# A change to a kernel

A Trainium2 kernel in raw Bass. Each change is traced through the code before it is run; then its result is given, and at the end why.

## The inputs

From the reference program:

~~~python
D_MODEL = 1024
BATCH = 1
SEQ = 256
DEPTH = 2
M_HEADS = 4
M_HEAD_DIM = 256
M_WIDTH = M_HEADS * M_HEAD_DIM
M_CHUNK = 128
CONV_WIDTH = 5
ATT_SLOTS = 8
ATT_HEAD_DIM = 64
ATT_PATTERNS = ((128, 1), (512, 4), (2048, 16))
N_PATTERNS = 3
ATT_HEADS = ATT_SLOTS * N_PATTERNS
ATT_WIDTH = ATT_HEADS * ATT_HEAD_DIM
ATT_OUT = ATT_SLOTS * ATT_HEAD_DIM
D_FF = -(-8 * D_MODEL // (3 * 256)) * 256
DN_ALPHA = (2 * DEPTH) ** 0.25
DN_BETA = (8 * DEPTH) ** -0.25
LN_EPS = 1e-5
NEG = -1e30
IN_SECTIONS = (2 * M_WIDTH, M_WIDTH, M_WIDTH, 4 * M_HEADS, 3 * ATT_WIDTH, 2 * D_MODEL)
N_IN = sum(IN_SECTIONS)
SSM_HEAD_DIM = 64
SSM_HEADS = D_MODEL // SSM_HEAD_DIM
SSM_WIDTH = SSM_HEADS * SSM_HEAD_DIM
SSM_GROUPS = 2
SSM_STATE = 128
SSM_CONV = 7
SSM_CHUNK = 128
ATTN_HEAD_DIM = 64
ATTN_HEADS = D_MODEL // ATTN_HEAD_DIM
ATTN_KV_HEADS = ATTN_HEADS // 4
ATTN_WIDTH = ATTN_HEADS * ATTN_HEAD_DIM
KV_WIDTH = ATTN_KV_HEADS * ATTN_HEAD_DIM
WINDOW = 128
ATTN_BLOCK = 128
def setup_inputs(seed=0):
    out = dict(first_inputs(seed))
    for name, value in second_inputs(seed + 1).items():
        if name != "x":
            out[name + "_2"] = value
    return out
def setup_inputs(seed=0):
    import zlib
    import numpy as np
    out = dict(_drawn_inputs(seed))
    spreads = {}
    factors = {'conv_w': 3.649,
     'conv_b': 64.0,
     'gn_w': 32.603,
     'b_ada': 3.549,
     'conv_b_2': 3.745,
     'attn_sink_2': 8.0,
     'ffn_conv_b_2': 8.0}
    for name, (base, spread) in spreads.items():
        noise = np.random.default_rng([zlib.crc32(name.encode()), seed]).standard_normal(out[name].shape)
        drawn = base * np.exp(spread * noise) if base else spread * noise
        out[name] = __import__('jax').numpy.asarray(drawn.astype(out[name].dtype))
    for name, factor in factors.items():
        out[name] = (out[name] * factor).astype(out[name].dtype)
    return out
~~~

## The kernel

This version passes the check below. Parts that the changes do not touch are left out, as marked.

~~~python
from contextlib import ExitStack
import math
import numpy as np
import concourse.bass as bass
from concourse import mybir
F32 = mybir.dt.float32
F32R = mybir.dt.float32r
ACT = mybir.ActivationFunctionType
ALU = mybir.AluOpType
AX = mybir.AxisListType.X
P = 128
T = 256
TT = T // P
D = 1024
KT = D // P
DEPTH = 2
# ... lines 17 to 20 left out
FP = FT // 2
# ... lines 22 to 30 left out
SPLIT = 2
HALF = CHUNK // 2
AHEAD = SPLIT
KB = 1024
# ... lines 35 to 40 stand in the diff
V_GN = V_CB + 2 * KT
V_LN1G, V_LN1B, V_LN2G, V_LN2B = (V_GN + KT * n for n in range(1, 5))
V_QS = V_LN2B + KT
V_END = V_QS + NPAT * SLOTS // 2
# ... lines 45 to 48 left out
def due(chunks, step):
    def until(n):
        return n + (AHEAD - 1 if chunks[n][0] in PROMPT else AHEAD) if n >= 0 else AHEAD - 1
    n = chunks.index(step)
    return range(until(n - 1) + 1, until(n) + 1)
def interleave(cover, steps):
    out, done = [], 0
    for n, c in enumerate(cover):
        out.append(c)
        want = (n + 1) * len(steps) // len(cover)
        out += steps[done:want]
        done = want
    return out
# ... lines 62 to 65 left out
def plan_first():
# ... lines 67 to 69 left out
        for slot, kind in ((0, "ml_scores"), (1, "ml_weigh"), (2, "ml_values"), (3, "ml_centre"), (5, "ml_turn")):
# ... lines 71 to 74 left out
    plan = [("u", 0)]
# ... lines 76 to 122 left out
def first_block(nc, ctx, A, hT, k):
    def sb(name, shape, dtype=F32):
        return ctx.enter_context(nc.sbuf_tensor(name, shape, dtype))
    def sem(name):
        return ctx.enter_context(nc.semaphore(name))
    ones_d, ident, eps, one = k["ones_d"], k["ident"], k["eps"], k["one"]
    vsum = k["vsum"]
    PB, MB = k["PB"], k["MB"]
# ... lines 131 to 146 left out
    def column(name, shape, at):
        return nc.alloc_sbuf_tensor_at(name, shape, F32, offset=k["ones1_at"] + at)
# ... lines 149 to 162 left out
    def place(name, shape, at, dtype=F32):
        shift = 0 if at < 60 else 128 if name.startswith("uP") else 512 if at >= 76 else 0
        return nc.alloc_sbuf_tensor_at(name, shape, dtype, offset=area + at * KB + shift)
# ... lines 166 to 186 left out
    W = place("W", [P, 2, 3 * T], 76)
# ... lines 188 to 190 left out
    S = place("S", [P, 2, 2, 2 * T], 76)
# ... lines 192 to 196 left out
    sq = place("sq", [P, KT, T], 92)
# ... lines 198 to 202 left out
    s_used = sem("weights_used")
# ... lines 204 to 275 left out
        kind, N = step
        return kind, N, *divmod(N, COUNT1[kind])
    def held(l, i):
        step = ("w2", FP * l - 1) if i == 0 else ("wo", 4 * l + 3)
# ... lines 280 to 283 left out
        return (kind, N) in HELD1 or kind == "wa" and N % 4 == 3
# ... lines 285 to 292 left out
        kind, N, l, i = local(step)
# ... lines 294 to 304 left out
    def subtract(eng, step, half):
# ... lines 306 to 310 left out
    PIECES = [(0, 0, 0, T), (0, 1, P, T), (1, 0, 0, P), (1, 1, 0, T)]
    PLACE = [0, T, T + P, 2 * T]
# ... lines 313 to 338 left out
    k.update(place=place, cen=cen, sq=sq, rstd=rstd, lnv=lnv, fold=fold, vecs=vecs, zc=zc, await_raw=await_raw,
             load_raw=load_raw, load_gates=load_gates, round_first=round_first, rest_first=rest_first,
             modulations=(s_ada, len(ADAS)), products=(s_used, 2 * len(MAIN1)), last_var=(s_var, 2 * DEPTH),
             s_scaled=s_scaled, turned=(s_hm, MH * DEPTH))
# ... lines 343 to 357 left out
    def tensor(pe):
        def split(step, half):
            pe.wait_ge(s_lo_dve, rests(step, half))
            return part(w_hi, step, half), part(w_lo, step, half)
# ... lines 362 to 371 left out
        def project(step, x, parts=None):
# ... lines 373 to 381 left out
        def project_first(step, x, ready, idle=0):
# ... lines 383 to 406 left out
        def attention_scores(l, n):
            pair, j = divmod(n, 2)
# ... lines 409 to 431 left out
        def attention_values(l, n):
            pair, j = divmod(n, 2)
# ... lines 434 to 449 left out
        for step in PLAN1:
# ... lines 451 to 597 left out
    def scalar(act):
# ... lines 599 to 606 left out
        def round_weights(n, halves=(0, 1)):
            if n >= len(MAIN1):
                return
            step = MAIN1[n]
            c = CHUNKS1.index(step)
            act.wait_ge(s_landed[c % RING], 16 * (c // RING + 1))
            for half in halves:
                if n >= SPLIT:
                    act.wait_ge(s_used, 2 * (n - SPLIT) + half + 1)
                act.activation(part(w_hi, step, half), raw_half(step, half), ACT.Copy).then_inc(s_hi, 1)
        for step in PLAN1:
# ... lines 618 to 720 left out
            elif kind == "att_v":
                pair, j = divmod(i, 2)
# ... lines 723 to 762 left out
    def vector(dve):
# ... lines 764 to 784 left out
        def rest_weights(n, halves=(0, 1)):
            if n < len(MAIN1):
                first = CHUNKS1.index(MAIN1[n - 1]) + 1 if n else 0
                for c in range(first, CHUNKS1.index(MAIN1[n])) if 1 in halves else ():
                    modulate(CHUNKS1[c])
                for half in halves:
                    subtract(dve, MAIN1[n], half)
# ... lines 792 to 800 left out
        for step in PLAN1:
# ... lines 802 to 842 left out
            elif kind == "gate_rows":
# ... lines 844 to 851 left out
                dve.tensor_tensor(gsrc[:], gate[:, 0::2, :], fcum[:], ALU.subtract).then_inc(s_rows, 1)
# ... lines 853 to 857 left out
                dve.tensor_tensor(rows[:, :, 1, :], rows[:, :, 0, :], fcum[:], ALU.subtract).then_inc(s_rows, 1)
# ... lines 859 to 893 left out
            elif kind == "ml_centre":
# ... lines 895 to 915 left out
                for tt in range(TT):
                    ins = dve.scalar_tensor_tensor(out=htok[:, N % 2, tt, :], in0=MB[2 + tt][:, 0:MD],
                                                   scalar=scale[:, tt, 0:1], in1=htok[:, N % 2, tt, :],
                                                   op0=ALU.mult, op1=ALU.add).then_inc(s_mcen, 1)
# ... lines 920 to 922 left out
            elif kind in ("o_take", "gbr_take"):
# ... lines 924 to 926 left out
                if kind == "o_take":
                    dve.wait_ge(s_hm, N + 1)
                    dve.scalar_tensor_tensor(out=hm[:, 2 * i:2 * i + 2, :], in0=th[:], scalar=1.0,
                                             in1=hm[:, 2 * i:2 * i + 2, :], op0=ALU.add, op1=ALU.mult).then_inc(s_hp, 1)
                    dve.wait_ge(s_hp, N + 1)
                else:
                    dve.tensor_scalar(gab[:, 2 * i:2 * i + 2, :], th[:], 1.0, 0.5, ALU.add, ALU.mult).then_inc(s_thu, 1)
# ... lines 934 to 941 left out
            elif kind == "att_s":
                b = i % 2
                pair, j = divmod(i, 2)
# ... lines 945 to 964 left out
            elif kind == "att_v":
                pair, j = divmod(i, 2)
                dve.wait_ge(s_oh, N + 1)
                hi, lo = (o[:, pair, :].rearrange("p (a j b) -> p j a b", j=2, b=2)[:, j] for o in (o_hi, o_lo))
                dve.tensor_tensor(lo, MB[2][:, 0:P].rearrange("p (a b) -> p a b", b=2), hi.bitcast(F32),
                                  ALU.subtract).then_inc(s_o, 1)
# ... lines 971 to 974 left out
            elif kind == "wb" and i == 0:
# ... lines 976 to 984 left out
                dve.tensor_tensor(mix_lo[:, 0:4, :], mix[:, 0:4, :], mix_hi[:, 0:4, :].bitcast(F32),
                                  ALU.subtract).then_inc(s_ml, 1)
# ... lines 987 to 993 left out
            elif kind == "wa":
                b = result(step)
                pair = slice(2 * i, 2 * i + 2)
                link(dve.tensor_tensor(sth[i % 2][:], halves(PB[b][:]), gab[:, pair, :], ALU.mult))
                dve.tensor_tensor(mix[:, pair, :], mix[:, pair, :], sth[i % 2][:], ALU.add).then_inc(s_mix, 1)
                dve.wait_ge(s_mix, 6 * l + 3 + i)
                dve.wait_ge(s_mh, 3 * l + i)
                dve.tensor_tensor(mix_lo[:, pair, :], mix[:, pair, :], mix_hi[:, pair, :].bitcast(F32),
                                  ALU.subtract).then_inc(s_ml, 1)
# ... lines 1003 to 1005 left out
            elif kind == "wo":
                b = result(step)
                for half in range(2):
                    kt = 2 * i + half
                    dve.scalar_tensor_tensor(out=hT[:, kt, :], in0=PB[b][:, half * T:(half + 1) * T],
                                             scalar=mod[:, 2 * KT + kt:2 * KT + kt + 1], in1=hT[:, kt, :],
                                             op0=ALU.mult, op1=ALU.add).then_inc(s_pre, 1)
                dve.wait_ge(s_pre, 16 * l + 2 * i + 2)
            elif kind == "ln":
                if i == 1:
                    for kt in range(KT):
# ... lines 1017 to 1020 left out
                        dve.scalar_tensor_tensor(out=hT[:, kt, :], in0=MB[kt // 2][:, kt % 2 * T:(kt % 2 + 1) * T],
                                                 scalar=mod[:, 5 * KT + kt:5 * KT + kt + 1], in1=hT[:, kt, :],
                                                 op0=ALU.mult, op1=ALU.add).then_inc(s_pre, 1)
                    dve.wait_ge(s_pre, 16 * l + 2 * KT)
                dve.wait_ge(s_mean, N + 1)
                for n in range(4):
                    part = slice(2 * n, 2 * n + 2)
                    mean = NB[i][0][:, 0:T].rearrange("p (o t) -> p o t", o=1).to_broadcast([P, 2, T])
                    dve.tensor_tensor(cen[:, part, :], hT[:, part, :], mean, ALU.subtract).then_inc(s_cen, 1)
# ... lines 1030 to 1050 left out
            elif kind == "w3":
# ... lines 1052 to 1058 left out
                dve.tensor_tensor(hid_lo[:, 2 * i:2 * i + 2, :], hf[:], hid_hi[:, 2 * i:2 * i + 2, :].bitcast(F32),
                                  ALU.subtract).then_inc(s_hid, 1)
# ... lines 1061 to 1071 left out
SH, SP, SG, SN = 16, 64, 2, 128
TAPS2, TAPS_FF = 7, 3
XBC = 12
# ... lines 1075 to 1081 left out
V2_D = V2_CB + XBC
V2_SN = V2_D + KT
V2_N2 = V2_SN + KT
V2_FW = V2_N2 + KT
V2_FB = V2_FW + TAPS_FF * FT
# ... lines 1087 to 1105 stand in the diff
            plan += [("wg", i), ("wu", i)]
        if i >= 1:
            plan += [("wd", i - 1)]
    return plan + [("add", 0)]
WEIGHTED2 = ("xbc", "ak2", "av2", "aq2", "z", "wo2", "wg", "wu", "wd")
PLAN2 = [(kind, COUNT2[kind] * l + i) for l in range(DEPTH) for kind, i in plan_second()]
CHUNKS2 = [s for s in PLAN2 if s[0] in WEIGHTED2]
MAIN2 = [s for s in CHUNKS2 if s[0] != "xbc"]
HELD2 = [("wd", FP * l + FP - 1) for l in range(DEPTH - 1)]
ROTATED2 = [s for s in PLAN2 if s[0] in WEIGHTED2 and s[0] not in ("wo2", "wd") or s[0] in ("group_norm", "rms") and s[1] % 2 == 0]
ROTATED2.append(("rms", 2 * DEPTH))
RAW0 = len(CHUNKS1) % RING
ENDS = {"hi": 2 * len(MAIN1), "lo_dve": 2 * len(MAIN1), "used": 2 * len(MAIN1), "u": 16 * DEPTH, "uf": 16 * DEPTH,
        "uh": 16 * DEPTH, "hid": DEPTH * FP, "hidh": DEPTH * FP, "hf": DEPTH * FP, "th": DEPTH * FP, "zc": 8 * DEPTH,
        "cacc": 8 * DEPTH, "asc": 2 * SLOTS * DEPTH, "am": SLOTS * DEPTH, "ae": SLOTS * DEPTH, "an": SLOTS * DEPTH, "at": 2 * SLOTS * DEPTH, "pt": 2 * SLOTS * DEPTH, "av": 2 * SLOTS * DEPTH,
        "o": SLOTS * DEPTH, "oh": SLOTS * DEPTH, "var": 2 * DEPTH, "rstd": 2 * DEPTH, "small": 32, "one": DEPTH,
        "gw_hi": DEPTH, "gw_lo": DEPTH, "pre": 16 * DEPTH}
# ... lines 1123 to 1127 left out
def second_block(nc, ctx, A, hT, k):
    def sb(name, shape, dtype=F32):
        at = free[0]
        free[0] = at + -(-4 * math.prod(shape[1:]) // 32) * 32
        return nc.alloc_sbuf_tensor_at(name, shape, dtype, offset=at)
    def parked(name, shape):
        at = spare[0]
        spare[0] = at + -(-4 * math.prod(shape[1:]) // 32) * 32
        return nc.alloc_sbuf_tensor_at(name, shape, F32, offset=at)
    def sem(name):
        return ctx.enter_context(nc.semaphore(name))
    ones_d, ones_g, ident, eps, one = k["ones_d"], k["ones_m"], k["ident"], k["eps2"], k["one"]
    free, spare = [k["base"]], [k["cact_at"]]
    PB, MB = k["PB"], k["MB"]
    raw, w_hi, w_lo, u_hi, u_lo, weights_at = (k[n] for n in ("raw", "w_hi", "w_lo", "u_hi", "u_lo", "weights_at"))
    vec = parked("vec2", [P, DEPTH, V2_END])
    wdt = parked("wdt", [P, DEPTH, KT, 2 * SH])
    alog = parked("alog", [SH, DEPTH, 2])
    bdt = parked("bdt", [2 * SH, DEPTH])
# ... lines 1147 to 1153 stand in the diff
    zc = sb("zc2", [P, 2, 2, T + 2 * pad])
    zf = sb("zf", [P, 2, 2, T + 2 * padf])
    cacc = sb("cacc2", [P, 2, T])
    cth = sb("cth2", [P, 2, T])
    aexp = sb("aexp", [SH, 2])
    cols = nc.alloc_sbuf_tensor_at("cols", [P, 2, TT, 2, SH], F32, offset=k["ones1_at"])
    band = sb("band", [P, AH, 3 * P])
    mx = sb("mx2", [P, ABUF, 2, 2])
# ... lines 1162 to 1168 stand in the diff
    xbc = place("xbc", [P, XBC, T], 0)
# ... lines 1170 to 1183 stand in the diff
    kT = place("kT2", [P, KV, T], 74)
    vA = place("vA2", [P, TT, KV * 64], 78)
    sq = place("sq2", [P, KT, T], 0)
    grs = place("grs", [P, SG, T], 8)
# ... lines 1188 to 1191 left out
    S = place("S2", [P, ABUF, 2, 2, T], 12)
# ... lines 1193 to 1200 left out
     s_at, s_pt, s_av, s_o, s_oh, s_var, s_rstd, s_small, s_landed, s_dve, s_act, s_one16, s_dw_hi, s_dw_lo, s_x) = (
# ... lines 1202 to 1217 left out
    s_ach = sem("decay_rows_rounded")
    s_acl = sem("decay_rows_rest")
# ... lines 1220 to 1223 left out
    s_cbm = sem("cb_masked")
    s_xt = sem("x_turned")
    s_xtok = sem("x_tokens_ready")
    s_bc = sem("decay_spread")
    s_ex = sem("decay_exponents_ready")
    s_ee = sem("decay_exps_ready")
    s_w = sem("ssd_weights_ready")
    s_y = sem("ssd_values_done")
    s_yT = sem("ssd_output_ready")
    s_zth = sem("z_tanh_ready")
    s_zs = sem("z_silu_ready")
    s_yg = sem("ssd_gated")
    s_ysq = sem("ssd_squares_ready")
# ... lines 1237 to 1241 left out
    s_q = sem("queries_ready")
# ... lines 1243 to 1245 left out
    PIECES = [(0, 0, 0, T), (0, 1, P, T), (1, 0, 0, P), (1, 1, 0, T)]
    PLACE = [0, T, T + P, 2 * T]
    def local(step):
        kind, N = step
        return kind, N, *divmod(N, COUNT2[kind])
    def held(l, i):
        return due(CHUNKS2, ("wd", FP * l - 1)) if i == 0 else [CHUNKS2.index(("wu", FP * l))]
    def rounded_at(step):
        later = [("wu", FP * l) for l in range(DEPTH)]
        return [n for n in due(CHUNKS2, step) if n < len(CHUNKS2) and step not in HELD2 and CHUNKS2[n] not in later]
    def column(l, at):
        return vec[:, l, at:at + 1]
    def done(step):
        return 2 * CHUNKS2.index(step) + 2
    def rests(step, half):
        return 2 * MAIN2.index(step) + half + 1
    def raw_half(step, half):
        return raw[:, slot2(CHUNKS2.index(step)), half * HALF:(half + 1) * HALF]
    def part(w, step, half):
        return w[:, MAIN2.index(step) % SPLIT, half * HALF:(half + 1) * HALF]
    def subtract(eng, step, half):
        eng.wait_ge(s_hi, ENDS["hi"] + 2 * MAIN2.index(step) + half + 1)
        eng.tensor_tensor(part(w_lo, step, half), raw_half(step, half), part(w_hi, step, half).bitcast(F32),
                          ALU.subtract).then_inc(s_lo_dve, 1)
# ... lines 1270 to 1272 left out
        kind, N, l, i = local(step)
# ... lines 1274 to 1277 left out
    def sync(sp):
# ... lines 1279 to 1284 left out
        for c in range(len(CHUNKS2)):
# ... lines 1286 to 1297 left out
            if CHUNKS2[c][0] == "wg" and CHUNKS2[c][1] in [FP * l + 2 for l in range(DEPTH - 1)]:
                sp.wait_ge(s_o, ENDS["o"] + SH // 2 * (CHUNKS2[c][1] // FP + 1))
# ... lines 1300 to 1304 left out
    def tensor(pe):
        def split(step, half):
            pe.wait_ge(s_lo_dve, ENDS["lo_dve"] + rests(step, half))
            return part(w_hi, step, half), part(w_lo, step, half)
# ... lines 1309 to 1361 left out
        def accumulate(step, banks, x, tile, first, last, halves=(0, 1)):
# ... lines 1363 to 1385 left out
        def sum_squares(out, norm, pair):
            pe.wait_ge(s_sq, 4 * (norm - 1) + pair + 1)
# ... lines 1388 to 1390 left out
        def attention_scores(l, n):
            kv, j = divmod(n, 2)
            U = PAIRS * l + n
            if n == 0:
                pe.wait_ge(s_q, 4 * l + 4)
# ... lines 1396 to 1406 left out
        def attention_turn(l, n):
            U = PAIRS * l + n
            pe.wait_ge(s_an, ENDS["an"] + U + 1)
            if n == 0:
                pe.wait_ge(s_yrs, SG * l + SG)
# ... lines 1412 to 1430 left out
        for step in PLAN2:
# ... lines 1432 to 1476 left out
            elif kind == "cb":
                pe.wait_ge(s_xbc, 6 * l + 2)
                for g in range(SG):
                    for s in range(TT):
                        m = pe.matmul(MB[g][:, s * T:(s + 1) * T], xbc[:, KT + g, s * P:(s + 1) * P],
                                      xbc[:, KT + SG + g, :], start=True, stop=True)
                m.then_inc(s_cb, 1)
            elif kind == "x_turn":
# ... lines 1485 to 1487 left out
                if i >= 2:
                    pe.wait_ge(s_xtok, N - 1)
                tt, t0 = i // 2, i % 2 * 4
# ... lines 1491 to 1517 stand in the diff
                if N == 0:
                    pe.wait_ge(s_const, 5)
                for n in range(4):
                    m = pe.matmul(out[:, 0:T], ones_g[:], sq[:, 4 * i + n, :], start=n == 0, stop=n == 3)
# ... lines 1522 to 1528 stand in the diff
            elif kind == "att2_v":
                attention_values(l, i)
            elif kind in ("wo2", "wo2_rest"):
                if kind == "wo2" and i < 4:
                    pe.wait_ge(s_yn, 4 * l + i + 1)
                if kind == "wo2" and i >= 4:
                    pe.wait_ge(s_o, ENDS["o"] + KT * l + 2 * (i - 4) + 2)
                if i == 7:
                    accumulate_last(step, PB, (o_hi, o_lo), 2 * (i % 4), 2 * l + 1)
                else:
                    accumulate(("wo2", N), PB, (y_hi, y_lo) if i < 4 else (o_hi, o_lo), 2 * (i % 4), i == 0, False,
                               (0,) if kind == "wo2" else (1,))
# ... lines 1541 to 1550 left out
    def scalar(act):
# ... lines 1552 to 1559 left out
        def round_weights(n, halves=(0, 1)):
            if n >= len(CHUNKS2) or CHUNKS2[n] not in MAIN2:
                return
            act.wait_ge(s_landed[slot2(n)], landed2(n))
            main = MAIN2.index(CHUNKS2[n])
            for half in halves:
                if main >= SPLIT:
                    act.wait_ge(s_used, ENDS["used"] + done(MAIN2[main - SPLIT]) - 1 + half)
                else:
                    act.wait_ge(*k["products"])
                act.activation(part(w_hi, CHUNKS2[n], half), raw_half(CHUNKS2[n], half), ACT.Copy).then_inc(s_hi, 1)
# ... lines 1571 to 1576 left out
        for step in PLAN2:
# ... lines 1578 to 1581 left out
            if kind == "rms":
                act.preload_act_table_set(LOG_EXP)
                if N == 0:
                    shift = k["vecs"][:, DEPTH - 1, V_LN2B:V_LN2B + KT]
                    for kt in range(KT):
                        act.wait_ge(k["s_scaled"], kt + 1)
                        act.activation(sqn[:, kt, :], k["cen"][:, kt, :], ACT.Square, bias=shift[:, kt:kt + 1]).then_inc(s_sq0, 1)
                for n in range(4) if N else ():
                    act.wait_ge(s_x, ENDS["pre"] + 4 * (N - 1) + n + 1)
                    act.activation(sqn[:, 2 * n:2 * n + 2, :], hT[:, 2 * n:2 * n + 2, :], ACT.Square).then_inc(s_sq, 1)
                for n in held(l, i) if N else ():
                    round_weights(n, (0,))
# ... lines 1594 to 1596 left out
                act.activation(rstd[:], lnv[:], ACT.Exp, scale=-0.5).then_inc(s_rstd, 1)
                for n in range(4):
                    act.wait_ge(s_uf, ENDS["uf"] + 8 * N + 2 * n + 2)
                    act.activation(u_hi[:, 2 * n:2 * n + 2, :], uf[:, 2 * n:2 * n + 2, :], ACT.Copy)\
                       .then_inc(s_uh, 2)
                for n in held(l, i) if N else ():
# ... lines 1603 to 1609 stand in the diff
                act.wait_ge(s_dtb, l + 1)
                for d in range(2):
                    act.dma_start(dtr[:, d, :], dflat[SH * d:SH * (d + 1), :]).then_inc(s_dtd, 16)
            elif kind == "dt_rows":
                act.wait_ge(s_dtd, 32 * l + 32)
                act.preload_act_table_set(LOG_EXP)
                link(act.activation(aexp[:], alog[:, l], ACT.Exp))
                link(act.activation(spl[:], dtr[:], ACT.Abs))
                link(act.activation(spl[:], spl[:], ACT.Exp, scale=-1.0))
                act.activation(spl[:], spl[:], ACT.Ln, bias=one[0:SH, :]).then_inc(s_sp, 1)
            elif kind == "xbc":
                b, n = result(step), 6 * l + XBC_ORDER.index(i)
                if n >= 2:
                    act.wait_ge(s_xbc, n - 1)
                centre_tap(sth[n % 2], b, l, V2_CW + pad * XBC + 2 * i, V2_CB + 2 * i)
                act.activation(zc[:, n % 2, :, pad:pad + T], halves(PB[b][:]), ACT.Copy).then_inc(s_zc, 1)
                act.wait_ge(s_cacc, ENDS["cacc"] + n + 1)
                act.activation(xbc[:, 2 * i:2 * i + 2, :], sth[n % 2][:], ACT.Silu).then_inc(s_xbc, 1)
            elif kind == "ak2":
                b = result(step)
                act.wait_ge(s_cbm, l + 1)
                for half in range(2):
                    for lo in (0, 64):
                        ins = act.activation(kT[lo:lo + 64, half::2, :], halves(PB[b][64 * half:64 * half + 64, :]),
                                             ACT.Copy)
                ins.then_inc(s_k, 1)
            elif kind == "av2":
                b = result(step)
                act.activation(vA[:], halves(PB[b][:]), ACT.Copy).then_inc(s_v, 1)
            elif kind == "aq2":
                b = result(step)
                dst = qT[:, 2 * i:2 * i + 2, :].rearrange("p a (j t) -> p (a j) t", t=P)[:, :, ::-1]
                act.activation(dst, PB[b][:].rearrange("p (a t) -> p a t", t=P), ACT.Copy, scale=0.125)\
                   .then_inc(s_q, 1)
            elif kind == "z":
                b = result(step)
                if i < 2:
                    act.wait_ge(s_xbc, 6 * l + 6)
                if N >= 2:
# ... lines 1649 to 1664 stand in the diff
                    act.preload_act_table_set(LOG_EXP)
                out = PB[turn(step)] if i == 0 else MB[2]
                link(act.activation(grs[:, i, :], out[:, 0:T], ACT.Ln, bias=eps[:, 0:1]))
                act.activation(grs[:, i, :], grs[:, i, :], ACT.Exp, scale=-0.5).then_inc(s_yrs, 1)
                for n in range(2):
                    pair = slice(4 * i + 2 * n, 4 * i + 2 * n + 2)
                    act.wait_ge(s_yf, 2 * N + n + 1)
                    act.activation(y_hi[:, pair, :], yT[:, pair, :], ACT.Copy).then_inc(s_yh, 1)
            elif kind == "att2_t":
                for odd in range(2):
# ... lines 1675 to 1677 left out
                    act.activation(PT[:, odd].rearrange("p a b -> p (a b)"), MB[2 + odd][:], ACT.Copy).then_inc(s_pt, 1)
            elif kind == "att2_v":
                kv, j = divmod(i, 2)
                act.wait_ge(s_av, ENDS["av"] + 2 * N + 2)
                act.activation(o_hi[:, 2 * kv:2 * kv + 2, j * P:(j + 1) * P][:, :, ::-1],
                               halves(MB[2][:, 0:2 * P]), ACT.Copy).then_inc(s_oh, 1)
# ... lines 1684 to 1692 left out
            elif kind == "wg":
# ... lines 1694 to 1697 left out
                act.activation(zf[:, i % 2, :, padf:padf + T], halves(PB[b][:]), ACT.Copy).then_inc(s_zf, 1)
            elif kind == "wu":
# ... lines 1700 to 1702 left out
                act.activation(hid_hi[:, 2 * i:2 * i + 2, :], hf[:], ACT.Copy).then_inc(s_hidh, 1)
    def vector(dve):
# ... lines 1705 to 1726 left out
        def rest_weights(n, halves=(0, 1)):
            if n < len(CHUNKS2) and CHUNKS2[n] in MAIN2:
                for half in halves:
                    subtract(dve, CHUNKS2[n], half)
        dve.wait_ge(s_small, ENDS["small"] + 80)
        for step in PLAN2:
# ... lines 1733 to 1736 left out
            if kind == "rms":
# ... lines 1738 to 1741 left out
                for n in range(5):
# ... lines 1743 to 1747 left out
                    if n:
                        pair = slice(2 * n - 2, 2 * n)
                        dve.wait_ge(s_uh, ENDS["uh"] + 8 * N + 2 * n)
                        dve.tensor_tensor(u_lo[:, pair, :], uf[:, pair, :], u_hi[:, pair, :].bitcast(F32),
                                          ALU.subtract).then_inc(s_u, 2)
# ... lines 1753 to 1755 left out
                if N == 0:
# ... lines 1757 to 1761 left out
                    dve.memset(ones_g[:], 1.0 * SG / D).then_inc(s_const, 1)
                    dve.wait_ge(s_const, 5)
                if i == 0:
                    dve.wait_ge(s_dw_hi, ENDS["gw_hi"] + l + 1)
# ... lines 1766 to 1771 stand in the diff
                dve.wait_ge(s_dtd, 32 * l + 32)
                dve.wait_ge(s_sp, l + 1)
                link(dve.scalar_tensor_tensor(out=dtr[:], in0=dtr[:], scalar=0.0, in1=spl[:], op0=ALU.max, op1=ALU.add))
# ... lines 1775 to 1781 stand in the diff
            elif kind == "dt_columns":
# ... lines 1783 to 1789 stand in the diff
                convolve(l, sth[n % 2], zc[:, n % 2], V2_CW, 2 * i, TAPS2, XBC).then_inc(s_cacc, 1)
                dve.wait_ge(s_cacc, ENDS["cacc"] + n + 1)
            elif kind == "cb":
                dve.wait_ge(s_cb, l + 1)
                dve.wait_ge(s_tri, 16 * l + 16)
                for g in range(SG):
                    for (d, s, t0, t1), at in zip(PIECES, PLACE):
                        ins = dve.tensor_tensor(cbm[:, g, at:at + t1 - t0], MB[g][:, s * T + t0:s * T + t1],
                                                tri[:, at:at + t1 - t0], ALU.mult)
                ins.then_inc(s_cbm, 1)
                dve.wait_ge(s_cbm, l + 1)
            elif kind == "z":
                dve.wait_ge(s_zth, N + 1)
                b = turn(step)
                dve.scalar_tensor_tensor(out=zs[:, 2 * i:2 * i + 2, :], in0=sth[i % 2][:], scalar=1.0,
                                         in1=two(PB[b][:]), op0=ALU.add, op1=ALU.mult).then_inc(s_zs, 1)
            elif kind == "x_turn":
                if i == 0:
                    dve.wait_ge(s_col, l + 1)
                dve.wait_ge(s_xt, N + 1)
                for d in range(2):
                    to = xtok[d][:, i // 2, i % 2 * 512:i % 2 * 512 + 512].rearrange("p (h c) -> p h c", c=SP)
                    dt = cols[:, 1, i // 2, d, i % 2 * 8:i % 2 * 8 + 8].rearrange("p (h o) -> p h o", o=1)
# ... lines 1813 to 1841 stand in the diff
                for n in range(2):
                    for kt in range(4 * i + 2 * n, 4 * i + 2 * n + 2):
                        ins = dve.scalar_tensor_tensor(out=yT[:, kt, :], in0=yT[:, kt, :], scalar=column(l, V2_SN + kt),
                                                       in1=grs[:, i, :], op0=ALU.mult, op1=ALU.mult)
                    ins.then_inc(s_yf, 1)
                for n in range(2):
                    pair = slice(4 * i + 2 * n, 4 * i + 2 * n + 2)
                    dve.wait_ge(s_yh, 2 * N + n + 1)
                    dve.tensor_tensor(y_lo[:, pair, :], yT[:, pair, :], y_hi[:, pair, :].bitcast(F32),
                                      ALU.subtract).then_inc(s_yn, 1)
            elif kind == "att2_s":
# ... lines 1853 to 1856 left out
                if i >= ABUF:
                    dve.wait_ge(s_at, ENDS["at"] + 2 * (N - ABUF) + 2)
# ... lines 1859 to 1868 left out
                dve.tensor_tensor(es[:, b], sink, mx[:, b], ALU.subtract).then_inc(s_am, 1)
# ... lines 1870 to 1879 left out
            elif kind == "att2_v":
# ... lines 1881 to 1883 left out
                dve.tensor_tensor(lo, two(MB[2][:, 0:2 * P]), hi.bitcast(F32), ALU.subtract).then_inc(s_o, 1)
# ... lines 1885 to 1896 left out
            elif kind == "wu":
# ... lines 1898 to 1905 left out
                dve.tensor_tensor(hid_lo[:, 2 * i:2 * i + 2, :], hf[:], hid_hi[:, 2 * i:2 * i + 2, :].bitcast(F32),
                                  ALU.subtract).then_inc(s_hid, 1)
# ... lines 1908 to 1918 left out
    k.update(last_bank=PB[ROTATED2.index(("rms", 2 * DEPTH)) % BANKS], sqn=sqn, y=uf, rstd2=rstd, lnv2=lnv, final=final, s_sq=s_sq)
    return {"sync": sync, "tensor": tensor, "scalar": scalar, "vector": vector, "gpsimd": gpsimd}
def epilogue(nc, ctx, A, hT, k):
    def sem(name):
        return ctx.enter_context(nc.semaphore(name))
    sq, y, rstd, lnv, w = k["sqn"], k["y"], k["rstd2"], k["lnv2"], k["final"]
    s_y, s_out = sem("final_ready"), sem("output_stored")
# ... lines 1926 to 1928 left out
    def sync(sp):
        for n in range(4):
            sp.wait_ge(s_y, 2 * n + 2)
# ... lines 1932 to 1939 left out
    def scalar(act):
        act.preload_act_table_set(LOG_EXP)
        for n in range(4):
            act.wait_ge(s_x, added + n + 1)
            act.activation(sq[:, 2 * n:2 * n + 2, :], hT[:, 2 * n:2 * n + 2, :], ACT.Square).then_inc(s_sq, 1)
# ... lines 1945 to 1948 left out
        act.activation(rstd[:], lnv[:], ACT.Exp, scale=-0.5).then_inc(s_rstd, 1)
    def vector(dve):
        dve.wait_ge(s_rstd, ENDS["rstd"] + norms + 1)
        for kt in range(KT):
            dve.scalar_tensor_tensor(out=y[:, kt, :], in0=hT[:, kt, :], scalar=w[:, kt:kt + 1], in1=rstd[:],
                                     op0=ALU.mult, op1=ALU.mult).then_inc(s_y, 1)
# ... lines 1955 to 1957 left out
def prologue(nc, ctx, A, hT, k):
    def sem(name):
        return ctx.enter_context(nc.semaphore(name))
    place, cen, sq, rstd, lnv, fold, vecs, zc = (
# ... lines 1962 to 1974 left out
    s_w = [sem(f"x_weights_landed{i}") for i in range(KT)]
    s_row, s_rowc, s_rowd = sem("bias_row_projected"), sem("bias_row_copied"), sem("bias_row_stored")
    psum = k["PB"]
    k.update(s_rowc=s_rowc, s_rowd=s_rowd, bias_row=bias_row)
    def sync(sp):
        sp.dma_start(x[:], A["xT"]).then_inc(s_x, 16)
        sp.dma_start(c[:], A["c"].to_broadcast([P, D])).then_inc(s_c, 16)
        sp.dma_start(vecs[:], A["vec1"]).then_inc(s_in, 16)
        sp.dma_start(k["ident"][:], A["ident"]).then_inc(s_in, 16)
# ... lines 1984 to 1986 left out
        for i in range(KT):
            if i == KT // 2:
                k["load_raw"](sp, 0)
            sp.dma_start(w[:, i, :], A["first_ada"][i]).then_inc(s_w[i], 16)
# ... lines 1991 to 2005 left out
    def scalar(act):
# ... lines 2007 to 2009 left out
        for n in range(2):
            act.wait_ge(s_cen, n + 1)
            act.activation(sq[:, 4 * n:4 * n + 4, :], cen[:, 4 * n:4 * n + 4, :], ACT.Square).then_inc(s_sq, 1)
# ... lines 2013 to 2017 left out
        act.activation(rstd[:], lnv[:], ACT.Exp, scale=-0.5).then_inc(s_rstd, 1)
        k["round_first"](act)
        act.wait_ge(s_row, 1)
        act.activation(bias_row[:], psum[2][0:AH, :], ACT.Copy).then_inc(s_rowc, 1)
    def vector(dve):
        pad = TAPS1 // 2
        dve.memset(k["ones_d"][:], 1.0 / D).then_inc(s_const, 1)
        dve.memset(k["ones_m"][:], 1.0 / MD).then_inc(s_const, 1)
        dve.memset(k["vsum"][:], 1.0).then_inc(s_const, 1)
        dve.memset(k["one"][:], 1.0).then_inc(s_const, 1)
# ... lines 2028 to 2034 left out
        for n in range(2):
            part = slice(4 * n, 4 * n + 4)
            mean = psum[0][:, 0:T].rearrange("p (o t) -> p o t", o=1).to_broadcast([P, 4, T])
            dve.tensor_tensor(cen[:, part, :], x[:, part, :], mean, ALU.subtract).then_inc(s_cen, 1)
        dve.wait_ge(s_cen, 2)
        dve.wait_ge(s_c, 17)
        for i in range(KT):
            dve.wait_ge(s_w[i], 16)
# ... lines 2043 to 2051 left out
        dve.tensor_tensor(fold[:, 1, :], dots[:, 0:KT], vecs[:, 0, V_ADA:V_ADA + KT], ALU.add).then_inc(s_dve, 1)
        dve.scalar_tensor_tensor(out=fold[:, 0, :], in0=dots[:, KT:2 * KT], scalar=1.0,
                                 in1=vecs[:, 0, V_ADA + KT:V_ADA + 2 * KT], op0=ALU.add, op1=ALU.add).then_inc(s_dve, 1)
# ... lines 2055 to 2062 left out
        def sb(name, shape, dtype=F32):
            return ctx.enter_context(nc.sbuf_tensor(name, shape, dtype))
# ... lines 2065 to 2069 left out
        k["MB"] = [ctx.enter_context(nc.psum_tensor(f"mixed{i}", [P, 2 * T], F32)) for i in range(4)]
# ... lines 2071 to 2111 left out
def columns(w, width=PAIR):
    layers, r, cols = w.shape
    w = w.reshape(layers, r // P, P, cols // width, width // P, P).transpose(0, 3, 2, 4, 1, 5)
    return w.reshape(layers, cols // width, P, r // P * width)
def rows_of(w, tiles=2):
    layers, r, cols = w.shape
# ... lines 2118 to 2204 left out
~~~

## The check

Each version is built for the chip and then run in the instruction-level simulator with its race detector on. The run must end, and the outputs must be finite and agree with the reference within bounds. A version can fail by a data race, a semaphore race, a deadlock, NaN or inf, wrong values, a read of memory that it has not written, or a refusal by the build. The simulator fills memory that was never written with NaN and refuses most reads of bytes that still belong to an earlier tile.

## Change 1, to the kernel above

~~~diff
--- before.py
+++ after.py
@@ -35,6 +35,7 @@
 TURN, VALUES = 2, 3
 ABUF = 3
 BANKS = 4
+WBUF = 4
 LOG_EXP = "natural_log_exp_and_others"
 V_ADA, V_NEXT, V_CW = 0, 6 * KT, 8 * KT
 V_CB = V_CW + TAPS1 * 2 * KT
@@ -1087,19 +1088,20 @@
 V2_SINK = V2_FB + FT
 V2_END = V2_SINK + AH
 PAIRS = AH // 2
-ATT2 = """s0 a0 e0 g b0 s1 p0 a1 e1 b1 s2 p1 t0 a2 e2 v0 b2 s3 p2 t1 a3 e3 v1 s4 p3 t2 b3 e4 v2 s5 p4 t3 a4 e5 v3
-s6 p5 t4 b4 e6 v4 s7 p6 t5 a5 e7 v5 p7 t6 b5 v6 a6 t7 b6 v7 a7""".split()
+SSD = """z0 z1 x0 x1 z2 x2 x3 D0 D1 W0 W1 z3 V0 D2 D3 W2 W3 k0 Y0 V1 D4 D5 W4 W5 l0 Y1 V2 D6 D7 W6 W7 q0 Y2 V3 D8 D9 W8 W9 q1 Y3
+V4 D10 D11 W10 W11 G q2 Y4 V5 D12 D13 W12 W13 q3 Y5 V6 D14 D15 W14 W15 a0 Y6 b0""".split()
+ATT2 = """V7 s0 a1 Y7 e0 s1 b1 p0 g e1 s2 p1 t0 a2 e2 v0 s3 p2 t1 b2 e3 v1 s4 p3 t2 a3 e4 v2 s5 p4 t3 b3 e5 v3 s6 p5 t4 a4 e6 v4
+s7 p6 t5 b4 a5 e7 v5 p7 t6 b5 a6 v6 t7 b6 v7 a7""".split()
 COUNT2 = {"rms": 2, "dt": 1, "dt_rows": 1, "xbc": XBC // 2, "dt_columns": 1, "cb": 1, "ak2": 1, "av2": 1, "aq2": 4, "z": 4,
-          "x_turn": 4, "ssd": SH + VALUES, "group_norm": 2, "att2_s": PAIRS, "att2_e": PAIRS, "att2_p": PAIRS, "att2_t": PAIRS, "att2_v": PAIRS, "wo2": 8, "wo2_rest": 8,
+          "x_turn": 4, "ssd_decay": SH, "ssd_weights": SH, "ssd_values": SH // 2, "ssd_gate": SH // 2, "group_norm": 2, "att2_s": PAIRS, "att2_e": PAIRS, "att2_p": PAIRS, "att2_t": PAIRS, "att2_v": PAIRS, "wo2": 8, "wo2_rest": 8,
           "wg": FP, "wu": FP, "wd": FP, "add": 1}
 def plan_second():
     plan = [("rms", 0), ("xbc", 4), ("dt", 0), ("xbc", 5), ("dt_rows", 0), ("xbc", 0), ("cb", 0)]
     plan += [("xbc", 1), ("dt_columns", 0), ("xbc", 2), ("xbc", 3)]
-    ssd = [("x_turn", i) for i in range(4)] + [("ssd", i) for i in range(SH + VALUES)]
-    plan += interleave([("z", i) for i in range(4)] + [("ak2", 0), ("av2", 0)] + [("aq2", i) for i in range(4)], ssd)
-    plan.insert(plan.index(("ssd", 11)) + 1, ("group_norm", 0))
-    kinds = {"s": "att2_s", "e": "att2_e", "p": "att2_p", "t": "att2_t", "v": "att2_v", "a": "wo2", "b": "wo2_rest"}
-    plan += [("group_norm", 1) if word == "g" else (kinds[word[0]], int(word[1:])) for word in ATT2]
+    kinds = {"z": "z", "x": "x_turn", "D": "ssd_decay", "W": "ssd_weights", "V": "ssd_values", "Y": "ssd_gate", "k": "ak2",
+             "l": "av2", "q": "aq2", "s": "att2_s", "e": "att2_e", "p": "att2_p", "t": "att2_t", "v": "att2_v",
+             "a": "wo2", "b": "wo2_rest"}
+    plan += [("group_norm", "Gg".index(word)) if word in "Gg" else (kinds[word[0]], int(word[1:])) for word in SSD + ATT2]
     plan += [("rms", 1)]
     for i in range(FP + 1):
         if i < FP:
@@ -1147,7 +1149,6 @@
     final = parked("final_weight", [P, KT])
     wdt_hi = sb("wdt_hi", [P, KT, 2 * SH], F32R)
     wdt_lo = sb("wdt_lo", [P, KT, 2 * SH], F32R)
-    rstd_at = free[0]
     rstd = sb("rstd2", [P, T])
     lnv = sb("lnv2", [P, T])
     pad, padf = TAPS2 // 2, TAPS_FF // 2
@@ -1162,7 +1163,7 @@
     nmx = sb("nmx2", [P, ABUF, 2, 2])
     es = sb("es", [P, ABUF, 2, 2])
     den = sb("den2", [P, ABUF, 2, 2])
-    sel_r = sb("sel_r", [SH, SH], F32R)
+    sel_r = sb("sel_r", [3 * SH, SH], F32R)
     area = behind(weights_at, free[0], 64)
     def place(name, shape, at, dtype=F32):
         return nc.alloc_sbuf_tensor_at(name, shape, dtype, offset=area + at * KB)
@@ -1170,14 +1171,14 @@
     xtok = [place("xtok_fwd", [P, TT, D], 12), place("xtok_bwd", [P, TT, D], 26)]
     cbm = place("cbm", [P, SG, 3 * T], 20)
     tri = place("tri", [P, 3 * T], 74)
-    W = place("W2", [P, ABUF, 3 * T], 37)
+    W = place("W2", [P, WBUF, 3 * T], 37)
     dtr = place("dtr", [SH, 2, T], 43)
     spl = place("spl", [SH, 2, T], 45)
     dflat = place("dt_flat", [2 * SH, T], 45)
     acum = place("acum", [SH, 2, T], 47)
     one16 = place("one16", [SH, T], 49)
-    ac_hi = place("decay_hi", [SH, 2, T], 34, F32R)
-    ac_lo = nc.alloc_sbuf_tensor_at("decay_lo", [SH, 2, T], F32R, offset=rstd_at)[:]
+    decay = place("decay", [3 * SH, 2, T], 34, F32R)
+    ac_hi, ac_lo = decay[0:SH], decay[2 * SH:3 * SH]
     yT = place("yT", [P, KT, T], 50)
     zs = place("zs", [P, KT, T], 58)
     qT = place("qT2", [P, KT, T], 66)
@@ -1491,27 +1492,27 @@
                 for b in range(4):
                     m = pe.transpose(MB[2 + i % 2][:, b * P:(b + 1) * P], xbc[:, t0 + b, tt * P:(tt + 1) * P], ident[:])
                 m.then_inc(s_xt, 1)
-            elif kind == "ssd":
-                if i < SH:
-                    if i == 0:
-                        pe.wait_ge(s_cbm, l + 1)
-                        pe.wait_ge(s_xtok, 4 * l + 4)
-                        pe.wait_ge(s_acl, l + 1)
-                    if i >= 2:
-                        pe.wait_ge(s_ex, SH * l + i - 1)
-                    row = sel_r[:, i:i + 1].to_broadcast([SH, P])
-                    pe.matmul(MB[i % 2][:], row, ac_hi[:, :, :], start=True, stop=False)
-                    pe.matmul(MB[i % 2][:], row, ac_lo, start=False, stop=True).then_inc(s_bc, 1)
-                if i >= VALUES:
-                    h = i - VALUES
-                    pe.wait_ge(s_w, SH * l + h + 1)
-                    if h % 2 == 0 and h >= 4:
-                        pe.wait_ge(s_yT, KT * l + h // 2 - 1)
-                    for n, ((d, s, t0, t1), at) in enumerate(zip(PIECES, PLACE)):
-                        m = pe.matmul(MB[2 + h // 2 % 2][64 * (h % 2):64 * (h % 2) + 64, t0:t1],
-                                      xtok[d][:, s, h * SP:(h + 1) * SP], W[:, h % ABUF, at:at + t1 - t0],
+            elif kind == "ssd_values":
+                if i == 0:
+                    pe.wait_ge(s_xtok, 4 * l + 4)
+                pe.wait_ge(s_w, SH * l + 2 * i + 2)
+                if i >= 2:
+                    pe.wait_ge(s_yT, KT * l + i - 1)
+                for n, ((d, s, t0, t1), at) in enumerate(zip(PIECES, PLACE)):
+                    for h in (2 * i, 2 * i + 1):
+                        m = pe.matmul(MB[2 + i % 2][64 * (h % 2):64 * (h % 2) + 64, t0:t1],
+                                      xtok[d][:, s, h * SP:(h + 1) * SP], W[:, h % WBUF, at:at + t1 - t0],
                                       start=n == 0, stop=n == 3, skip_group_check=True)
-                    m.then_inc(s_y, 1)
+                        if n == 3:
+                            m.then_inc(s_y, 1)
+            elif kind == "ssd_decay":
+                if i == 0:
+                    pe.wait_ge(s_cbm, l + 1)
+                    pe.wait_ge(s_acl, l + 1)
+                if i >= 2:
+                    pe.wait_ge(s_ex, SH * l + i - 1)
+                pe.matmul(MB[i % 2][:], sel_r[:, i:i + 1].to_broadcast([3 * SH, P]), decay[:, :, :],
+                          start=True, stop=True).then_inc(s_bc, 1)
             elif kind == "group_norm":
                 out = bank(step) if i == 0 else MB[2]
                 pe.wait_ge(s_ysq, 4 * N + 4)
@@ -1522,7 +1523,7 @@
                 m.then_inc(s_yvar, 1)
             elif kind == "att2_s":
                 if i == 0:
-                    pe.wait_ge(s_yT, KT * l + KT)
+                    pe.wait_ge(s_ex, SH * l + SH)
                 attention_scores(l, i)
             elif kind == "att2_t":
                 attention_turn(l, i)
@@ -1603,7 +1604,8 @@
                     round_weights(n, (1,))
                 if N == 0:
                     act.wait_ge(s_small, ENDS["small"] + 80)
-                    act.activation(sel_r[:], ident[0:SH, 0:SH], ACT.Copy).then_inc(s_ach, 1)
+                    act.activation(sel_r[0:2 * SH, :], ident[0:2 * SH, 0:SH], ACT.Copy)
+                    act.activation(sel_r[2 * SH:3 * SH, :], ident[2 * SH:3 * SH, 2 * SH:3 * SH], ACT.Copy).then_inc(s_ach, 1)
                 if i == 0:
                     act.activation(wdt_hi[:], wdt[:, l], ACT.Copy).then_inc(s_dw_hi, 1)
             elif kind == "dt":
@@ -1649,16 +1651,15 @@
                     act.wait_ge(s_zs, N - 1)
                 act.activation(sth[i % 2][:], halves(PB[b][:]), ACT.Tanh, scale=0.5).then_inc(s_zth, 1)
             elif kind == "dt_columns":
+                act.wait_ge(s_one16, ENDS["one"] + 2 * l + 2)
                 act.wait_ge(s_ac, l + 1)
-                act.activation(ac_hi[:], acum[:], ACT.Copy).then_inc(s_ach, 1)
-            elif kind == "ssd":
-                if i < SH:
-                    act.wait_ge(s_ex, SH * l + i + 1)
-                    act.activation(W[:, i % ABUF, :], W[:, i % ABUF, :], ACT.Exp).then_inc(s_ee, 1)
-                if i > VALUES and i % 2 == 0:
-                    pair = (i - 4) // 2
-                    act.wait_ge(s_yg, KT * l + pair + 1)
-                    act.activation(sq[:, pair, :], yT[:, pair, :], ACT.Square).then_inc(s_ysq, 1)
+                act.activation(ac_hi, acum[:], ACT.Copy).then_inc(s_ach, 1)
+            elif kind == "ssd_decay":
+                act.wait_ge(s_ex, SH * l + i + 1)
+                act.activation(W[:, i % WBUF, :], W[:, i % WBUF, :], ACT.Exp).then_inc(s_ee, 1)
+            elif kind == "ssd_gate":
+                act.wait_ge(s_yg, KT * l + i + 1)
+                act.activation(sq[:, i, :], yT[:, i, :], ACT.Square).then_inc(s_ysq, 1)
             elif kind == "group_norm":
                 act.wait_ge(s_yvar, N + 1)
                 if i == 0:
@@ -1766,6 +1767,7 @@
                     dve.tensor_tensor(wdt_lo[:], wdt[:, l], wdt_hi[:].bitcast(F32), ALU.subtract).then_inc(s_dw_lo, 1)
             elif kind == "dt":
                 dve.memset(one16[:], 1.0).then_inc(s_one16, 1)
+                dve.memset(decay[:, :, :].bitcast(F32), 0.0).then_inc(s_one16, 1)
                 dve.wait_ge(s_dt, l + 1)
                 dve.tensor_scalar(dflat[:], MB[1][0:2 * SH, 0:T], bdt[:, l:l + 1], None, ALU.add).then_inc(s_dtb, 1)
             elif kind == "dt_rows":
@@ -1775,7 +1777,7 @@
                 for d in range(2):
                     ins = dve.tensor_scalar(spl[:, d, :], dtr[:, d, :], aexp[:, d:d + 1], -1.0, ALU.mult, ALU.mult)
                 link(ins)
-                dve.wait_ge(s_one16, ENDS["one"] + l + 1)
+                dve.wait_ge(s_one16, ENDS["one"] + 2 * l + 2)
                 for d, way in ((0, slice(None)), (1, slice(None, None, -1))):
                     ins = dve.tensor_tensor_scan(acum[:, d, way], one16[:], spl[:, d, way], 0.0, ALU.mult, ALU.add)
                 ins.then_inc(s_ac, 1)
@@ -1783,7 +1785,7 @@
                 dve.wait_ge(s_colt, l + 1)
                 dve.tensor_copy(cols[:].rearrange("p a b c d -> p (a b c d)"), MB[3][:, 0:8 * SH]).then_inc(s_col, 1)
                 dve.wait_ge(s_ach, l + 2)
-                dve.tensor_tensor(ac_lo, acum[:], ac_hi[:].bitcast(F32), ALU.subtract).then_inc(s_acl, 1)
+                dve.tensor_tensor(ac_lo, acum[:], ac_hi.bitcast(F32), ALU.subtract).then_inc(s_acl, 1)
             elif kind == "xbc":
                 n = 6 * l + XBC_ORDER.index(i)
                 dve.wait_ge(s_zc, ENDS["zc"] + n + 1)
@@ -1813,29 +1815,26 @@
                     ins = dve.tensor_tensor(to, MB[2 + i % 2][:].rearrange("p (h c) -> p h c", c=SP),
                                             dt.to_broadcast([P, 8, SP]), ALU.mult)
                 ins.then_inc(s_xtok, 1)
-            elif kind == "ssd":
-                if i < SH:
-                    dve.wait_ge(s_bc, SH * l + i + 1)
-                    if i >= ABUF:
-                        dve.wait_ge(s_y, SH * l + i - ABUF + 1)
-                    for (d, s, t0, t1), at in zip(PIECES, PLACE):
-                        ins = dve.tensor_scalar(W[:, i % ABUF, at:at + t1 - t0], MB[i % 2][:, d * T + t0:d * T + t1],
-                                                cols[:, 0, s, d, i:i + 1], 0.0, ALU.subtract, ALU.min)
-                    ins.then_inc(s_ex, 1)
-                if 1 <= i <= SH:
-                    h = i - 1
-                    dve.wait_ge(s_ee, SH * l + h + 1)
-                    w = W[:, h % ABUF, :]
-                    dve.tensor_tensor(w, w, cbm[:, h // (SH // SG), :], ALU.mult).then_inc(s_w, 1)
-                if i > VALUES and i % 2 == 0:
-                    pair = (i - 4) // 2
-                    dve.wait_ge(s_y, SH * l + 2 * pair + 2)
-                    dve.scalar_tensor_tensor(out=yT[:, pair, :], in0=xbc[:, pair, :], scalar=column(l, V2_D + pair),
-                                             in1=MB[2 + pair % 2][:, 0:T], op0=ALU.mult, op1=ALU.add).then_inc(s_yT, 1)
-                    dve.wait_ge(s_yT, KT * l + pair + 1)
-                    dve.wait_ge(s_zs, 4 * l + pair // 2 + 1)
-                    dve.scalar_tensor_tensor(out=yT[:, pair, :], in0=zs[:, pair, :], scalar=0.5, in1=yT[:, pair, :],
-                                             op0=ALU.mult, op1=ALU.mult).then_inc(s_yg, 1)
+            elif kind == "ssd_decay":
+                dve.wait_ge(s_bc, SH * l + i + 1)
+                if i >= WBUF:
+                    dve.wait_ge(s_y, SH * l + 2 * ((i - WBUF) // 2) + 2)
+                for (d, s, t0, t1), at in zip(PIECES, PLACE):
+                    ins = dve.tensor_scalar(W[:, i % WBUF, at:at + t1 - t0], MB[i % 2][:, d * T + t0:d * T + t1],
+                                            cols[:, 0, s, d, i:i + 1], 0.0, ALU.subtract, ALU.min)
+                ins.then_inc(s_ex, 1)
+            elif kind == "ssd_weights":
+                dve.wait_ge(s_ee, SH * l + i + 1)
+                w = W[:, i % WBUF, :]
+                dve.tensor_tensor(w, w, cbm[:, i // (SH // SG), :], ALU.mult).then_inc(s_w, 1)
+            elif kind == "ssd_gate":
+                dve.wait_ge(s_y, SH * l + 2 * i + 2)
+                dve.scalar_tensor_tensor(out=yT[:, i, :], in0=xbc[:, i, :], scalar=column(l, V2_D + i),
+                                         in1=MB[2 + i % 2][:, 0:T], op0=ALU.mult, op1=ALU.add).then_inc(s_yT, 1)
+                dve.wait_ge(s_yT, KT * l + i + 1)
+                dve.wait_ge(s_zs, 4 * l + i // 2 + 1)
+                dve.scalar_tensor_tensor(out=yT[:, i, :], in0=zs[:, i, :], scalar=0.5, in1=yT[:, i, :],
+                                         op0=ALU.mult, op1=ALU.mult).then_inc(s_yg, 1)
             elif kind == "group_norm":
                 dve.wait_ge(s_yg, 4 * N + 4)
                 dve.wait_ge(s_yrs, N + 1)
~~~

### Trace

1. The hunks, in order.
 - `WBUF = 4` is new.
 - The plan: `SSD` and `ATT2` strings replace `interleave`. The "ssd" kind becomes `ssd_decay` (D), `ssd_weights` (W), `ssd_values` (V) and `ssd_gate` (Y).
 - `rstd_at` goes. `sel_r` becomes [48, 16].
 - `W2` has four slots at 37 KB. `decay` is [48, 2, 256] at 34 KB, with `ac_hi` on rows 0-15 and `ac_lo` on rows 32-47.
 - Tensor: V and D handlers. MB[0..1] hold decays and MB[2..3] hold values, with s_w, s_yT, s_y, s_ex and s_bc. The first attention score waits on s_ex.
 - Scalar: two writes of `sel_r`, a wait on s_one16, and exp and square under new kinds.
 - Vector: a memset of `decay`, s_one16 counted by two per layer, and D, W and Y handlers.

2. Is every step present once? D0-D15, W0-W15, Y0-Y6 and V0-V6 are in `SSD`, V7 and Y7 in `ATT2`. z, x and q each have 0-3, and k0 and l0 appear once. G and g give the two norms. s, e, p, t and v each run 0-7. a0 and b0 are in `SSD`; a1-a7 and b1-b6 follow. The old plan also had no b7, because `i == 7` takes `accumulate_last`. The weighted order stays z0-z3, ak2, av2, aq2 0-3, wo2 0-7, so `CHUNKS2` is unchanged.

3. Does the single 48-row matmul give hi + lo? Rows 0-31 of `sel_r` are `ident[0:32, 0:16]`: an identity over 16 zero rows. Rows 32-47 are `ident[32:48, 32:48]`, an identity. Column i therefore selects hi row i and lo row i. Rows 16-31 of `decay` are zero from the memset, so no NaN enters through 0 × unwritten. Starts are 0 and 32. The two SBUF inputs of the `ac_lo` subtract both start at partition 0, so the quadrant hazard the Trainium skill describes for VectorE does not arise.

4. Can the memset erase `ac_hi`, or come too late? Layer 0 adds 2 to s_one16 and layer 1 adds 2 more. ACT waits for `ENDS["one"] + 2 * l + 2`, which needs both memsets of that layer, and only then writes `ac_hi`. DVE waits for the same value before the scan, hence before `ac_lo`. In layer 1 the old readers of `decay` on PE are D0-D15, and DVE waited on s_bc for each. The memset writes through an F32 view while the matmul reads F32R. Zero is exact in either form; the Trainium skill does not say whether a build check objects to this view.

5. Is `sel_r` ready? Only its second ACT write increments s_ach, and the ACT queue is strict FIFO by the Trainium skill's PSUM page. DVE waits `s_ach, l + 2` and then posts s_acl; PE D0 waits `s_acl, l + 1`. Both rows and both writes are covered.

6. `W2` is 4 × 768 × 4 = 12,288 bytes, so it covers 37-49 KB. Slot 2 overlays dtr and the first KB of spl/dflat; slot 3 overlays the rest of spl and acum at 47-49. `one16` starts at 49 and is clear. Does D2 or D3 destroy acum early? Its readers are the scan's successors: the turn into MB[3] (DVE waits s_colt), the ACT rounding (s_ach) and the DVE subtract (s_acl). PE D0 waits s_acl and DVE D0 waits s_bc, so every W write follows them. In layer 1 DVE has already waited s_y for every V at its Y step. Closed.

7. W slot reuse. D4 waits s_y ≥ 2, both heads of V0, and reuses slot 0. D5 waits 2 and reuses slot 1. D10 waits 2·3+2 = 8, V3, whose heads 6 and 7 use slots 2 and 3; D10 takes slot 2. D15 waits 2·5+2 = 12, V5, and takes head 11's slot 3. Each V precedes its D in the plan: V0 before D4, V3 before D10, V5 before D14. No cycle. ACT's exp waits s_ex, W waits s_ee, and V waits s_w = 2i+2.

8. PSUM. D_i for i ≥ 2 waits s_ex ≥ i-1, so D_(i-2) has been read from MB[i%2]. V2 waits s_yT ≥ 1, Y0's read of MB[2]; V7 waits 7l-free count 8l+6, Y5's read of MB[3]. V0 and V1 follow x_turn through `s_xtok, 4 * l + 4`. Within V the two heads interleave on partitions 0-63 and 64-127. Their `start` clears fall in different quadrants, and the first piece covers 0..T, so clearing by one head cannot hit the other. All pieces use the full 128 rows, so no different row tiles share the bank.

9. The score step s0 now runs before Y7. The s_ex ≥ 16 wait covers D14 and D15 in MB[0..1]; Y7 still reads MB[3]. The bank lines of `attention_scores` are left out. g writes MB[2] after s_ysq, which follows Y7. t0 uses MB[2..3] and waits `s_yrs, SG * l + SG`, after g.

10. S at 12-24 KB overlays xtok_fwd and part of cbm. V7 reads xtok_fwd on PE before s0. MATMULs complete in program order by the Trainium skill's TensorE page, so a DVE wait on the score matmul covers V7, and with it cbm's last reader W15, for which V7 waits on s_w. S ends below xtok_bwd at 26.

11. Norms and output. G sits after Y3: s_ysq reaches 8l+4 = 4N+4 with N = 2l. a0 and a1 need s_yn 4l+1 and 4l+2, from G. a2 follows g. a4 needs two att2_v steps, and v0-v3 precede it; a5 needs v3, a6 needs v5, a7 needs v7. All hold. Between s_i and t_(i-3), s3 follows t0 and s7 follows t4.

12. Does a0 overwrite a PB bank still being read? Formerly s0's `pe.wait_ge(s_q, 4 * l + 4)` stood before a0 on PE. Now a0 runs before s0, and the printed line gives it only `s_yn, 4 * l + 1`. V6, D14 and D15 wait on s_w 14 and s_ex 14, which do not prove that ACT has copied q3. The body of `accumulate`, where a bank wait for `first` would stand, is left out. This stays open and cannot be called a fault from printed lines.

13. Could a/b spacing lock ACT against PE? Between a2 and b2 PE now has v0, s3 and t1. The passing plan had v1, s4 and t2 between a3 and b3, the same dependence of a turn on the preceding values. The rounding lines for wo2 are left out. On PE the a1-b1 gap adds only s1, which needs DVE's s0, issued before a1.

14. No printed line yields a cycle, a lost value or unwritten bytes. The riskiest access is a0's write over the PB banks beside ACT's read of q3, whose guard would be in the unprinted `accumulate`. Next comes the F32 memset of an F32R operand. Among the new printed accesses, the widest one, W slot 3 over acum, is closed by `pe.wait_ge(s_acl, l + 1)`. The forecast is a pass, with a race at a0 as the main alternative.

Verdict before the run: it passes the check (chance of passing: 66 in 100).

### Result

The version failed with a data race.

~~~text
PsumBankConflict: PSUM bank conflict (core 0): PE WRITE(projected1) and the earlier Activation READ(projected1) both use PSUM bank 1, partitions 0-31, and nothing orders them: the earlier instruction is Activation instruction #910 and engine PE is only synchronized with Activation instructions through #908.
Prior Instruction I-18839 : ACT Activation wait:S[weights_used]>=372 out=[dt.float32@qT2_132_set+1663:[[2048, 128], [128, 4], [-1, 128]]] in=[dt.float32@projected1_set:[[512, 128], [1, 512]], 0, 0.125, 0] func=ActivationFunctionType.Copy  update:S[queries_ready]++1
Current Instruction I-11392 :  PE Matmult out=[dt.float32@projected1_set:[[512, 128], [1, 256]]] in=[dt.float32r@y_hi_137_set:[[2048, 128], [1, 256]], dt.float32r@w_hi_set+256:[[4096, 128], [1, 128]]] start_tensor_calc=True stop_tensor_calc=False tile_size=(128, 128) tile_position=(0, 0) 
~~~

## Trying a fix

Step 12 found this. The message's `qT2` offset 1663 is 3·512 + 127, so Activation #910 is q3 reading `projected1`; PE, ordered only through #908, starts a0 there. `s_yn` comes from G, before q2 and q3, so a0 itself needs `s_q` at `4 * l + 4`.

~~~diff
--- before.py
+++ after.py
@@ -1531,4 +1531,6 @@
                 attention_values(l, i)
             elif kind in ("wo2", "wo2_rest"):
+                if kind == "wo2" and i == 0:
+                    pe.wait_ge(s_q, 4 * l + 4)
                 if kind == "wo2" and i < 4:
                     pe.wait_ge(s_yn, 4 * l + i + 1)
~~~

Each layer adds four to `s_q`, so a0 starts only after ACT has read the banks of all four query projections. DVE's reads of z are behind `s_yn`. The queries precede a0 on both queues, so the wait should close no cycle. The remaining risk is a second fault behind this one, in the reordered attention steps or in the left-out bodies of `accumulate` and `attention_scores`. A pass is more likely than not. Chance of passing: 75 in 100.

The patched version passed the check.

The run confirms the order: PE starts `wo2` 0 only after all four query copies, and the reordered plan passes the race detector and the value check; the patched version was not run on a chip. The patch cures the fault and keeps the whole change. It gives up only a0's start ahead of the copy of q3. No other place needed mending for the check; the same wait in `attention_scores` now adds nothing, since a0 precedes s0 on PE.

## Why change 1 failed

The deciding rule comes from the message and the Trainium skill's PSUM page: two engines on one bank and quadrant need an order. Before the change, s0 ran `pe.wait_ge(s_q, 4 * l + 4)` and a0 followed it on PE, so a0's writes came after ACT's reads of the banks of all four query projections.

A chip is exposed too: an overlap raises `PSUM_COLLISION`, and a late read takes a0's partial sums as queries. Whether the timing would make them meet is not run.

The trace in hindsight. Step 12 reached the place and the missing order, then closed nothing: "This stays open and cannot be called a fault from printed lines." It allowed that `accumulate` might hold a bank wait. The printed code leaned the other way: the only printed PE wait for all four queries is in `attention_scores` under `n == 0`, and the change moved a0 in front of it. That loss should have outweighed an imagined guard.

Step 12 also gives D14 the count 14; it waits `s_ex` 13, and only D15 waits 14, which alters nothing. Step 14 then forecast a pass while naming this access the riskiest, without a line that closes it. The F32 memset of `decay` raised in step 4 is no second fault in the check: the patched version keeps it and passes.

To carry over. When a plan is reordered so that a matmul overtakes a step holding a semaphore wait, recount what its own queue has waited for by then. If the reader of the bank it overwrites is no longer covered by any printed wait, treat the lost order as the leading fault.
